# Layer-norm hand-off between stages: ordering of normalisation, weight splits and transposes, plus a longer warm-up

A Trainium2 kernel in Tile, reviewed for correctness before it was run.

## The reference

~~~python
import math
import jax, jax.numpy as jnp
from jax import lax
import numpy as np
D_MODEL = 2048
BATCH = 1
SEQ = 256
DEPTH = 1
N_BRANCH = 4
BRANCH_WIDTH = D_MODEL // 4
ROPE_THETA = 500000.0
Q_BLOCK = 128
NORM_EPS = 1e-5
DIFF_HEADS = 4
DIFF_HEAD_DIM = BRANCH_WIDTH // (2 * DIFF_HEADS)
DIFF_V_DIM = 2 * DIFF_HEAD_DIM
DIFF_ROT = DIFF_HEAD_DIM // 4
GLA_HEADS = 4
GLA_DK = BRANCH_WIDTH // 2 // GLA_HEADS
GLA_DV = BRANCH_WIDTH // GLA_HEADS
GLA_GATE_RANK = 16
GLA_TAU = 16.0
GLA_CHUNK = 64
MLA_HEADS = 4
MLA_NOPE = 128
MLA_ROPE = 64
MLA_V = BRANCH_WIDTH // MLA_HEADS
MLA_Q_RANK = 384
MLA_KV_RANK = 128
SSD_HEADDIM = 64
SSD_INNER = BRANCH_WIDTH
SSD_HEADS = SSD_INNER // SSD_HEADDIM
SSD_GROUPS = 2
SSD_STATE = 128
SSD_CONV = 4
SSD_CONV_DIM = SSD_INNER + 2 * SSD_GROUPS * SSD_STATE
SSD_CHUNK = 128
D_FF = 256 * ((8 * D_MODEL // 3 + 255) // 256)
ALPHA = (2 * DEPTH) ** 0.25
BETA = (8 * DEPTH) ** -0.25
IN_SPLITS = [
    DIFF_HEADS * 2 * DIFF_HEAD_DIM, DIFF_HEADS * 2 * DIFF_HEAD_DIM, DIFF_HEADS * DIFF_V_DIM,
    GLA_HEADS * GLA_DK, GLA_HEADS * GLA_DK, GLA_HEADS * GLA_DV, GLA_GATE_RANK, BRANCH_WIDTH,
    MLA_Q_RANK, MLA_KV_RANK, MLA_ROPE,
    SSD_INNER, SSD_CONV_DIM, SSD_HEADS,
    N_BRANCH * D_MODEL,
]
N_IN = sum(IN_SPLITS)
kernel_name = "hybrid_diff_gla_mla_ssd_macaron_deepnorm"
def split_cols(t, sizes):
    return jnp.split(t, [int(i) for i in np.cumsum(sizes)[:-1]], axis=-1)
def layer_norm(x, g, b):
    xf = x.astype(jnp.float32)
    mu = jnp.mean(xf, axis=-1, keepdims=True)
    xc = xf - mu
    var = jnp.mean(xc * xc, axis=-1, keepdims=True)
    return (xc * lax.rsqrt(var + NORM_EPS) * g + b).astype(x.dtype)
def rms_norm(x, g):
    xf = x.astype(jnp.float32)
    return (xf * lax.rsqrt(jnp.mean(xf * xf, axis=-1, keepdims=True) + NORM_EPS) * g).astype(x.dtype)
def swiglu(h, w_gu, w_down):
    gate, up = jnp.split(h @ w_gu, 2, axis=-1)
    return (jax.nn.silu(gate) * up) @ w_down
def rope_tables(positions, rot_dim):
    inv = ROPE_THETA ** (-jnp.arange(0, rot_dim, 2, dtype=jnp.float32) / rot_dim)
    ang = positions.astype(jnp.float32)[..., None] * inv
    return jnp.cos(ang), jnp.sin(ang)
def apply_rope(x, cos, sin):
    x1, x2 = jnp.split(x, 2, axis=-1)
    return jnp.concatenate([x1 * cos - x2 * sin, x1 * sin + x2 * cos], axis=-1).astype(x.dtype)
def partial_rope(x, cos, sin, rot):
    return jnp.concatenate([apply_rope(x[..., :rot], cos, sin), x[..., rot:]], axis=-1)
def causal_softmax_attend(q, k, v, scale):
    bsz, m, nh, s, dk = q.shape
    nb = s // Q_BLOCK
    q_blocks = jnp.moveaxis(q.reshape(bsz, m, nh, nb, Q_BLOCK, dk), 3, 0)
    key_pos = jnp.arange(s)
    def one_block(args):
        qb, i = args
        sc = jnp.einsum('bmhqd,bmhkd->bmhqk', qb, k).astype(jnp.float32) * scale
        q_pos = i * Q_BLOCK + jnp.arange(Q_BLOCK)
        sc = jnp.where(q_pos[:, None] >= key_pos[None, :], sc, -jnp.inf)
        p = jax.nn.softmax(sc, axis=-1).astype(v.dtype)
        return jnp.einsum('bmhqk,bhkd->bmhqd', p, v)
    o = lax.map(one_block, (q_blocks, jnp.arange(nb)))
    return jnp.moveaxis(o, 0, 3).reshape(bsz, m, nh, s, v.shape[-1])
def chunk_scan(decay, inc):
    def step(state, xs):
        d, u = xs
        return (d * state + u).astype(state.dtype), state
    _, prev = lax.scan(step, jnp.zeros_like(inc[0]), (decay, inc))
    return prev
def diff_attention_branch(q, k, v, lam_params, subln_g, cos, sin, layer):
    bsz, s, _ = q.shape
    q = q.reshape(bsz, s, DIFF_HEADS, 2, DIFF_HEAD_DIM).transpose(0, 3, 2, 1, 4)
    k = k.reshape(bsz, s, DIFF_HEADS, 2, DIFF_HEAD_DIM).transpose(0, 3, 2, 1, 4)
    c, sn = cos[:, None, None], sin[:, None, None]
    q = partial_rope(q, c, sn, DIFF_ROT)
    k = partial_rope(k, c, sn, DIFF_ROT)
    v = v.reshape(bsz, s, DIFF_HEADS, DIFF_V_DIM).transpose(0, 2, 1, 3)
    o = causal_softmax_attend(q, k, v, DIFF_HEAD_DIM ** -0.5)
    lam_init = 0.8 - 0.6 * math.exp(-0.3 * layer)
    lp = lam_params.astype(jnp.float32)
    lam = jnp.exp(jnp.sum(lp[0] * lp[1])) - jnp.exp(jnp.sum(lp[2] * lp[3])) + lam_init
    o = o[:, 0] - lam.astype(o.dtype) * o[:, 1]
    o = rms_norm(o, subln_g) * (1.0 - lam_init)
    return o.transpose(0, 2, 1, 3).reshape(bsz, s, BRANCH_WIDTH)
def gla_branch(q, k, v, g_low, r, w_gate2, b_gate, norm_g):
    bsz, s, _ = q.shape
    nc = s // GLA_CHUNK
    def heads(t, d):
        return t.reshape(bsz, s, GLA_HEADS, d).transpose(0, 2, 1, 3).reshape(bsz, GLA_HEADS, nc, GLA_CHUNK, d)
    g = jax.nn.log_sigmoid((g_low @ w_gate2 + b_gate).astype(jnp.float32)) / GLA_TAU
    qc = heads(q, GLA_DK) * GLA_DK ** -0.5
    kc = heads(k, GLA_DK)
    vc = heads(v, GLA_DV)
    b = jnp.cumsum(heads(g, GLA_DK), axis=3)
    b_last = b[:, :, :, -1:, :]
    q_t = qc * jnp.exp(b)
    k_t = kc * jnp.exp(-b)
    mask = jnp.tril(jnp.ones((GLA_CHUNK, GLA_CHUNK), dtype=bool))
    att = jnp.where(mask, jnp.einsum('bhnid,bhnjd->bhnij', q_t, k_t), 0.0)
    o_intra = jnp.einsum('bhnij,bhnje->bhnie', att, vc)
    inc = jnp.einsum('bhnjd,bhnje->bhnde', kc * jnp.exp(b_last - b), vc)
    decay = jnp.swapaxes(jnp.exp(b_last), -1, -2)
    prev = jnp.moveaxis(chunk_scan(jnp.moveaxis(decay, 2, 0), jnp.moveaxis(inc, 2, 0)), 0, 2)
    o = o_intra + jnp.einsum('bhnid,bhnde->bhnie', q_t, prev)
    o = rms_norm(o, norm_g).reshape(bsz, GLA_HEADS, s, GLA_DV).transpose(0, 2, 1, 3).reshape(bsz, s, BRANCH_WIDTH)
    return (o * jax.nn.silu(r)).astype(q.dtype)
def mla_branch(c_q, c_kv, k_r, cos, sin, q_norm_g, w_uq, kv_norm_g, w_ukv):
    bsz, s, _ = c_q.shape
    q = (rms_norm(c_q, q_norm_g) @ w_uq).reshape(bsz, s, MLA_HEADS, MLA_NOPE + MLA_ROPE)
    q = jnp.concatenate([q[..., :MLA_NOPE], apply_rope(q[..., MLA_NOPE:], cos[:, :, None], sin[:, :, None])], axis=-1)
    kv = (rms_norm(c_kv, kv_norm_g) @ w_ukv).reshape(bsz, s, MLA_HEADS, MLA_NOPE + MLA_V)
    k_nope, v = kv[..., :MLA_NOPE], kv[..., MLA_NOPE:]
    k_rope = jnp.broadcast_to(apply_rope(k_r, cos, sin)[:, :, None, :], (bsz, s, MLA_HEADS, MLA_ROPE))
    k = jnp.concatenate([k_nope, k_rope], axis=-1)
    o = causal_softmax_attend(q.transpose(0, 2, 1, 3)[:, None], k.transpose(0, 2, 1, 3)[:, None],
                              v.transpose(0, 2, 1, 3), (MLA_NOPE + MLA_ROPE) ** -0.5)[:, 0]
    return o.transpose(0, 2, 1, 3).reshape(bsz, s, BRANCH_WIDTH)
def causal_depthwise_conv(x, w, b):
    kw, ch = w.shape
    out = lax.conv_general_dilated(x, w[:, None, :].astype(x.dtype), window_strides=(1,), padding=[(kw - 1, 0)],
                                   dimension_numbers=('NWC', 'WIO', 'NWC'), feature_group_count=ch)
    return out + b
def ssd_chunked(x, dt, a, bm, cm):
    bsz, s, nh, p = x.shape
    g, n = bm.shape[-2:]
    hg = nh // g
    nc = s // SSD_CHUNK
    xdt = (x * dt[..., None]).reshape(bsz, nc, SSD_CHUNK, g, hg, p)
    a_cum = jnp.cumsum((dt * a).reshape(bsz, nc, SSD_CHUNK, g, hg), axis=2)
    bc = bm.reshape(bsz, nc, SSD_CHUNK, g, n)
    cc = cm.reshape(bsz, nc, SSD_CHUNK, g, n)
    mask = jnp.tril(jnp.ones((SSD_CHUNK, SSD_CHUNK), dtype=bool))[:, :, None, None]
    seg = a_cum[:, :, :, None] - a_cum[:, :, None, :]
    lmat = jnp.exp(jnp.where(mask, seg, -jnp.inf))
    cb = jnp.einsum('bnigs,bnjgs->bnijg', cc, bc)
    y_diag = jnp.einsum('bnijg,bnijgh,bnjghp->bnighp', cb, lmat, xdt)
    decay_states = jnp.exp(a_cum[:, :, -1:] - a_cum)
    inc = jnp.einsum('bnjgs,bnjgh,bnjghp->bnghps', bc, decay_states, xdt)
    chunk_decay = jnp.exp(a_cum[:, :, -1])[..., None, None]
    prev = jnp.moveaxis(chunk_scan(jnp.moveaxis(chunk_decay, 1, 0), jnp.moveaxis(inc, 1, 0)), 0, 1)
    y_off = jnp.einsum('bnigs,bnghps,bnigh->bnighp', cc, prev, jnp.exp(a_cum))
    return (y_diag + y_off).reshape(bsz, s, nh, p)
def ssd_branch(z, xbc, dt, conv_w, conv_b, dt_bias, a_log, d_skip, norm_g):
    bsz, s, _ = z.shape
    xbc = jax.nn.silu(causal_depthwise_conv(xbc, conv_w, conv_b))
    xs, bm, cm = split_cols(xbc, [SSD_INNER, SSD_GROUPS * SSD_STATE, SSD_GROUPS * SSD_STATE])
    xs = xs.reshape(bsz, s, SSD_HEADS, SSD_HEADDIM)
    dt = jax.nn.softplus((dt + dt_bias).astype(jnp.float32))
    a = -jnp.exp(a_log.astype(jnp.float32))
    y = ssd_chunked(xs, dt, a, bm.reshape(bsz, s, SSD_GROUPS, SSD_STATE), cm.reshape(bsz, s, SSD_GROUPS, SSD_STATE))
    y = y + d_skip[:, None] * xs
    y = (y.reshape(bsz, s, SSD_INNER) * jax.nn.silu(z)).reshape(bsz, s, SSD_GROUPS, SSD_INNER // SSD_GROUPS)
    y = rms_norm(y, norm_g.reshape(SSD_GROUPS, SSD_INNER // SSD_GROUPS)).reshape(bsz, s, SSD_INNER)
    return y.astype(z.dtype)
def hybrid_mixer(h, layer, cos_d, sin_d, cos_m, sin_m, w_in, b_gate, diff_lambda, diff_subln_g,
                 gla_w_gate2, gla_b_gate, gla_norm_g, mla_q_norm_g, mla_w_uq, mla_kv_norm_g, mla_w_ukv,
                 ssd_conv_w, ssd_conv_b, ssd_dt_bias, ssd_a_log, ssd_d, ssd_norm_g, w_branch, w_out):
    bsz, s, _ = h.shape
    (a_q, a_k, a_v, b_q, b_k, b_v, b_glow, b_r, c_q, c_kv, c_kr,
     d_z, d_xbc, d_dt, gate_logits) = split_cols(h @ w_in, IN_SPLITS)
    o_a = diff_attention_branch(a_q, a_k, a_v, diff_lambda, diff_subln_g, cos_d, sin_d, layer)
    o_b = gla_branch(b_q, b_k, b_v, b_glow, b_r, gla_w_gate2, gla_b_gate, gla_norm_g)
    o_c = mla_branch(c_q, c_kv, c_kr, cos_m, sin_m, mla_q_norm_g, mla_w_uq, mla_kv_norm_g, mla_w_ukv)
    o_d = ssd_branch(d_z, d_xbc, d_dt, ssd_conv_w, ssd_conv_b, ssd_dt_bias, ssd_a_log, ssd_d, ssd_norm_g)
    gates = jax.nn.sigmoid((gate_logits + b_gate).astype(jnp.float32)).astype(h.dtype)
    gates = gates.reshape(bsz, s, N_BRANCH, D_MODEL)
    outs = (o_a, o_b, o_c, o_d)
    merged = gates[:, :, 0] * (o_a @ w_branch[0])
    for i in range(1, N_BRANCH):
        merged = merged + gates[:, :, i] * (outs[i] @ w_branch[i])
    return merged @ w_out
def setup_inputs(seed: int = 0) -> dict:
    key = jax.random.key(seed)
    ks = jax.random.split(key, 32)
    f32 = jnp.float32
    def nrm(k, shape, fan_in, gain=1.0):
        return jax.random.normal(k, shape, f32) * (gain * fan_in ** -0.5)
    def gain(k, shape):
        return 1.0 + 0.02 * jax.random.normal(k, shape, f32)
    def small(k, shape):
        return 0.02 * jax.random.normal(k, shape, f32)
    x = jax.random.normal(ks[0], (BATCH, SEQ, D_MODEL), f32)
    positions = (jax.random.randint(ks[1], (BATCH, 1), 0, 4096) + jnp.arange(SEQ)[None, :]).astype(jnp.int32)
    dt0 = jnp.exp(jax.random.uniform(ks[22], (DEPTH, SSD_HEADS), f32, math.log(1e-3), math.log(1e-1)))
    return {
        "x": x,
        "positions": positions,
        "ln_g": gain(ks[2], (DEPTH, 3, D_MODEL)),
        "ln_b": small(ks[3], (DEPTH, 3, D_MODEL)),
        "ffn1_w_gu": nrm(ks[4], (DEPTH, D_MODEL, 2 * D_FF), D_MODEL),
        "ffn1_w_down": nrm(ks[5], (DEPTH, D_FF, D_MODEL), D_FF, BETA),
        "ffn2_w_gu": nrm(ks[6], (DEPTH, D_MODEL, 2 * D_FF), D_MODEL),
        "ffn2_w_down": nrm(ks[7], (DEPTH, D_FF, D_MODEL), D_FF, BETA),
        "w_in": nrm(ks[8], (DEPTH, D_MODEL, N_IN), D_MODEL),
        "b_gate": small(ks[9], (DEPTH, N_BRANCH * D_MODEL)),
        "diff_lambda": 0.1 * jax.random.normal(ks[10], (DEPTH, 4, DIFF_HEAD_DIM), f32),
        "diff_subln_g": gain(ks[11], (DEPTH, DIFF_V_DIM)),
        "gla_w_gate2": nrm(ks[12], (DEPTH, GLA_GATE_RANK, GLA_HEADS * GLA_DK), GLA_GATE_RANK),
        "gla_b_gate": small(ks[13], (DEPTH, GLA_HEADS * GLA_DK)),
        "gla_norm_g": gain(ks[14], (DEPTH, GLA_DV)),
        "mla_q_norm_g": gain(ks[15], (DEPTH, MLA_Q_RANK)),
        "mla_w_uq": nrm(ks[16], (DEPTH, MLA_Q_RANK, MLA_HEADS * (MLA_NOPE + MLA_ROPE)), MLA_Q_RANK),
        "mla_kv_norm_g": gain(ks[17], (DEPTH, MLA_KV_RANK)),
        "mla_w_ukv": nrm(ks[18], (DEPTH, MLA_KV_RANK, MLA_HEADS * (MLA_NOPE + MLA_V)), MLA_KV_RANK),
        "ssd_conv_w": jax.random.uniform(ks[19], (DEPTH, SSD_CONV, SSD_CONV_DIM), f32, -SSD_CONV ** -0.5, SSD_CONV ** -0.5),
        "ssd_conv_b": small(ks[20], (DEPTH, SSD_CONV_DIM)),
        "ssd_dt_bias": dt0 + jnp.log(-jnp.expm1(-dt0)),
        "ssd_a_log": jnp.log(jax.random.uniform(ks[23], (DEPTH, SSD_HEADS), f32, 1.0, 16.0)),
        "ssd_d": gain(ks[24], (DEPTH, SSD_HEADS)),
        "ssd_norm_g": gain(ks[25], (DEPTH, SSD_INNER)),
        "w_branch": nrm(ks[26], (DEPTH, N_BRANCH, BRANCH_WIDTH, D_MODEL), BRANCH_WIDTH),
        "w_out": nrm(ks[27], (DEPTH, D_MODEL, D_MODEL), D_MODEL, BETA),
    }
def reference(x, positions, ln_g, ln_b, ffn1_w_gu, ffn1_w_down, ffn2_w_gu, ffn2_w_down, w_in, b_gate,
              diff_lambda, diff_subln_g, gla_w_gate2, gla_b_gate, gla_norm_g, mla_q_norm_g, mla_w_uq,
              mla_kv_norm_g, mla_w_ukv, ssd_conv_w, ssd_conv_b, ssd_dt_bias, ssd_a_log, ssd_d, ssd_norm_g,
              w_branch, w_out):
    cos_d, sin_d = rope_tables(positions, DIFF_ROT)
    cos_m, sin_m = rope_tables(positions, MLA_ROPE)
    h = x
    for l in range(DEPTH):
        h = layer_norm(ALPHA * h + 0.5 * swiglu(h, ffn1_w_gu[l], ffn1_w_down[l]), ln_g[l, 0], ln_b[l, 0])
        mix = hybrid_mixer(h, l, cos_d, sin_d, cos_m, sin_m, w_in[l], b_gate[l], diff_lambda[l], diff_subln_g[l],
                           gla_w_gate2[l], gla_b_gate[l], gla_norm_g[l], mla_q_norm_g[l], mla_w_uq[l],
                           mla_kv_norm_g[l], mla_w_ukv[l], ssd_conv_w[l], ssd_conv_b[l], ssd_dt_bias[l],
                           ssd_a_log[l], ssd_d[l], ssd_norm_g[l], w_branch[l], w_out[l])
        h = layer_norm(ALPHA * h + mix, ln_g[l, 1], ln_b[l, 1])
        h = layer_norm(ALPHA * h + 0.5 * swiglu(h, ffn2_w_gu[l], ffn2_w_down[l]), ln_g[l, 2], ln_b[l, 2])
    return h
_first_inputs = setup_inputs
def setup_inputs(seed=0):
    import zlib
    import numpy as np
    out = dict(_first_inputs(seed))
    spreads = {}
    factors = {'b_gate': 8.0,
     'diff_subln_g': 8.0,
     'gla_w_gate2': 3.673,
     'gla_b_gate': 8.0,
     'gla_norm_g': 8.0,
     'mla_q_norm_g': 8.0,
     'mla_kv_norm_g': 8.0,
     'ssd_conv_b': 5.724,
     'ssd_a_log': 5.652,
     'ssd_d': 8.0,
     'ssd_norm_g': 8.0}
    for name, (base, spread) in spreads.items():
        noise = np.random.default_rng([zlib.crc32(name.encode()), seed]).standard_normal(out[name].shape)
        drawn = base * np.exp(spread * noise) if base else spread * noise
        out[name] = __import__('jax').numpy.asarray(drawn.astype(out[name].dtype))
    for name, factor in factors.items():
        out[name] = (out[name] * factor).astype(out[name].dtype)
    return out
_narrow_inputs = setup_inputs
def setup_inputs(seed=0):
    out = dict(_narrow_inputs(seed))
    wider = {'diff_subln_g': 6.44,
     'gla_b_gate': 4.89,
     'gla_norm_g': 9.47,
     'ssd_dt_bias': 11.43,
     'ssd_a_log': 12.0,
     'ssd_d': 12.0,
     'ssd_norm_g': 5.52}
    for name, times in wider.items():
        mean = out[name].mean()
        out[name] = (mean + times * (out[name] - mean)).astype(out[name].dtype)
    return out
_drawn_inputs = setup_inputs
def setup_inputs(seed=0):
    import zlib
    import numpy as np
    out = dict(_drawn_inputs(seed))
    spreads = {}
    factors = {'ssd_d': 3.678}
    for name, (base, spread) in spreads.items():
        noise = np.random.default_rng([zlib.crc32(name.encode()), seed]).standard_normal(out[name].shape)
        drawn = base * np.exp(spread * noise) if base else spread * noise
        out[name] = __import__('jax').numpy.asarray(drawn.astype(out[name].dtype))
    for name, factor in factors.items():
        out[name] = (out[name] * factor).astype(out[name].dtype)
    return out
~~~

## The kernel before

This version passed the check below.

Parts that the change does not touch are left out, as marked.

~~~python
import math
from contextlib import ExitStack
import concourse.bass as bass
import concourse.tile as tile
from concourse import mybir
from concourse._compat import with_exitstack
F32 = mybir.dt.float32
F32R = mybir.dt.float32r
BF16 = mybir.dt.bfloat16
I32 = mybir.dt.int32
U32 = mybir.dt.uint32
AF = mybir.ActivationFunctionType
ALU = mybir.AluOpType
AX = mybir.AxisListType.X
PSUM = bass.MemoryType.PSUM
DRAM = bass.MemoryType.DRAM
P = 128
D = 2048
T = 2
DFF = 5632
NBLK = DFF // 256
EPS = 1e-5
ALPHA = 2.0 ** 0.25
PI = math.pi
C_ID, C_MLE, C_MGT, C_CM, C_CUM, C_SUF, C_GM, C_IND, C_INV = 0, 128, 256, 384, 640, 768, 896, 1024, 1026
C_END = 1026 + 40
R_LAM, R_SUB, R_GN, R_SN, R_D, R_DTB, R_AL, R_GB, R_QN, R_KN = 0, 256, 384, 512, 1024, 1032, 1040, 1048, 1304, 1688
R_END = 1816
B_XS, B_BC, B_Z, B_DQ, B_DK, B_DV, B_GQK, B_GV, B_GR = range(9)
MIX_STEPS = 3
WAIT = ((3, 4, 5, 6), (4, 5, 6, 7))
WARM = 9
def two_pi_parts(scale, bits, n):
    from fractions import Fraction
    pi = Fraction(314159265358979323846264338327950288419716939937510582097494459230781640628620899, 10 ** 80)
    rest = 2 * pi * scale
    out = []
    for _ in range(n - 1):
        e = math.floor(math.log2(float(rest)))
        q = Fraction(2) ** (e - bits + 1)
        part = (rest // q) * q
        out.append(float(part))
        rest -= part
    out.append(float(rest))
    return out
class Layer:
    def __init__(self, ctx, tc, a, out):
        self.ctx, self.tc, self.nc, self.a, self.out = ctx, tc, tc.nc, a, out
        self.bg = []
        self.later = []
        self.between = []
        self.steps = 0
        self.hl2 = None
        self.hold = None
        self.nchunk = 0
    def pool(self, name, side="right", bufs=1, **kw):
        return self.tc.tile_pool(name=name, bufs=bufs, side=side, reuse_waits="tile", **kw)
    def after(self, ins, prev):
        if prev is not None:
            order = mybir.DependencyInfo(mybir.DependencyClass.NoSync, mybir.DependencyReason.DATA)
            self.tc.add_manual_dep(ins.ins, prev.ins.name, order, reason="order")
    def split(self, src, n, name, step=None, into=None):
        nc = self.nc
        if into is not None:
            hi, lo = into(f"{name}_hi"), into(f"{name}_lo")
            self.split_to(src, hi, lo)
            return hi, lo
        k = self.nchunk
        self.nchunk += 1
        if self.hl2 is not None and k % 10 >= 4:
            p, b = self.hl2, 6
        else:
            p, b = self.hl, 4
        hi = p.tile([P, 1024], F32R, tag="whi", bufs=b, name=f"{name}_hi")
        lo = p.tile([P, 1024], F32R, tag="wlo", bufs=b, name=f"{name}_lo")
        for c in range(0, n, step or n):
            c = slice(c, c + (step or n))
            nc.scalar.copy(hi[:, c], src[:, c])
            self.after(nc.vector.tensor_tensor(lo[:, c], src[:, c], hi[:, c].bitcast(F32), op=ALU.subtract), self.hold)
        return hi, lo
    def load_split(self, w, name, into=None):
        nc = self.nc
        nk, n = w.shape[1], w.shape[2]
        raw = self.rawp.tile([P, 2048], F32, tag="raw", bufs=3, name=f"{name}_raw")
        per = max(1, 1024 // n) if into is None else 1
        parts = []
        step = None
        if self.fine:
            step = n
            for c in range(nk):
                nc.sync.dma_start(raw[:, c * n : (c + 1) * n], w[:, c])
                if c < 2 and self.between:
                    self.between.pop(0)()
            self.fine -= 1
        else:
            nc.sync.dma_start(raw[:, : nk * n], w.rearrange("p k n -> p (k n)"))
        for c in range(0, nk, per):
            m = min(per, nk - c)
            hi, lo = self.split(raw[:, c * n : (c + m) * n], m * n, f"{name}_{c}", step, into)
            if self.between:
                self.between.pop(0)()
            for j in range(m):
                parts.append((hi[:, j * n : (j + 1) * n], lo[:, j * n : (j + 1) * n]))
        return parts
    def mm3(self, ps, xh, xl, wh, wl, start, stop):
# ... lines 106 to 109 left out
    def gemm(self, name, ws, x, evac, lag=0, tail=0, pre=None, parts=None, ahead=None):
        n = ws[0].shape[2]
        G = len(ws)
        ps = [self.acc.tile([P, 512], F32, tag="acc", bufs=4, name=f"{name}_ps{t}") for t in range(T)]
        parts = parts or {}
        def mms(g, t):
            nk = ws[g].shape[1]
            for k in range(nk):
                xh, xl = x(g, k, t)
                wh, wl = parts[g][k]
                self.mm3(ps[t][:, :n], xh, xl, wh, wl, g == 0 and k == 0, g == G - 1 and k == nk - 1)
            if g == G - 1:
                if ahead is not None and t == 0:
                    ahead(t)
                evac(t, ps[t][:, :n])
                if ahead is not None and t == 1:
                    ahead(t)
            due = [f for c, f in self.later if c == 1]
# ... lines 128 to 131 left out
        for g in range(G):
# ... lines 133 to 136 left out
            mms(g, 0)
            cur = lag if g < G - 1 else 0
            if tail and G - tail <= g < G - 1:
                cur = g - (G - tail) + 1
            while g1 <= g - cur:
# ... lines 142 to 153 left out
    def tick(self):
        n = self.steps
        while n > 0 and self.bg:
            try:
                if next(self.bg[0]) == "full":
# ... lines 159 to 168 left out
    def gen(self, name):
        return self.genp.tile([P, 512], F32, tag="gen", bufs=4, name=name)
    def x_tiles(self, name):
        return (
            self.xp.tile([P, 512], F32R, tag="xh", bufs=8, name=f"{name}_h"),
            self.xp.tile([P, 512], F32R, tag="xl", bufs=8, name=f"{name}_l"),
        )
    def transpose_split(self, src, name):
        nc = self.nc
        ps = self.gen(f"{name}_tp")
        for j in range(src.shape[1] // P):
            nc.tensor.transpose(ps[:, j * P : (j + 1) * P], src[:, j * P : (j + 1) * P], self.ident)
        return ps
    def split_to(self, ps, hi, lo):
        nc = self.nc
        nc.scalar.copy(hi, ps)
        return nc.vector.tensor_tensor(lo, ps, hi.bitcast(F32), op=ALU.subtract)
    def rstd(self, pool, ms, n, eps, name, scale=None):
        nc = self.nc
        r = pool.tile([P, n], F32, tag=f"rstd{n}", bufs=2, name=name)
        nc.gpsimd.tensor_scalar_add(r, ms, eps)
        nc.gpsimd.tensor_tensor(r, r, self.mhalf[:, :n], op=ALU.pow)
        if scale is not None:
            nc.gpsimd.tensor_scalar_mul(r, r, scale)
        return r
    def load_gb(self, i, tiles):
        nc = self.nc
        self.g_bc, self.b_bc = tiles[:4], tiles[4:]
        for src, dst in (("ln_g", self.g_bc), ("ln_b", self.b_bc)):
            for nb in range(4):
                nc.sync.dma_start(dst[nb], self.a[src][i, nb * 512 : (nb + 1) * 512].partition_broadcast(P))
    def layer_norm(self, name, pool, y, stats, t, xs=None, store=None):
        nc = self.nc
        mv = pool.tile([P, 3], F32, tag="mv", bufs=2, name=f"{name}_mv{t}")
        if xs is not None:
            r = pool.tile([P, 1], F32, tag="rstd1", bufs=2, name=f"{name}_r{t}")
            def first(nb):
                yt = y[t][nb]
                nc.vector.scalar_tensor_tensor(yt, yt, mv[:, 0:1], self.g_bc[nb], op0=ALU.subtract, op1=ALU.mult)
            def second(nb):
                yt = y[t][nb]
                nc.vector.scalar_tensor_tensor(yt, yt, r, self.b_bc[nb], op0=ALU.mult, op1=ALU.add)
            def turn(nb):
                with self.tc.high_priority(4000):
                    xs[nb][t] = self.x_tiles(f"{name}_x{t}_{nb}")
                    ins = self.split_to(self.transpose_split(y[t][nb], f"{name}_{t}_{nb}"), *xs[nb][t])
                    if nb == 1:
                        self.hold = ins
            with self.tc.high_priority(4000), self.tc.manual_schedule(engines={nc.vector.engine}):
                nc.vector.bn_aggr(mv[:, 0:2], stats[t])
                nc.vector.tensor_scalar_add(r, mv[:, 1:2], 4 * EPS)
                nc.gpsimd.tensor_tensor(r, r, self.mhalf[:, :1], op=ALU.pow)
                first(0)
                first(1)
                second(0)
                second(1)
                first(2)
                first(3)
                second(2)
                second(3)
            for nb in range(4):
                self.later.append((WAIT[t][nb], lambda nb=nb: turn(nb)))
                if store is not None:
                    nc.sync.dma_start(store[t][:, nb * 512 : (nb + 1) * 512], y[t][nb])
            return
        nc.vector.bn_aggr(mv[:, 0:2], stats[t])
        r = self.rstd(pool, mv[:, 1:2], 1, 4 * EPS, f"{name}_r{t}")
        nc.gpsimd.tensor_scalar(mv[:, 2:3], mv[:, 0:1], r, -1.0, op0=ALU.mult, op1=ALU.mult)
        own = 3
        for nb in range(own, 4):
            yt = y[t][nb]
            nc.scalar.activation(yt, yt, AF.Identity, scale=r, bias=mv[:, 2:3])
            nc.gpsimd.tensor_tensor(yt, yt, self.g_bc[nb], op=ALU.mult)
        for nb in range(4):
            yt, g, b = y[t][nb], self.g_bc[nb], self.b_bc[nb]
            if nb < own:
                nc.vector.scalar_tensor_tensor(yt, yt, mv[:, 0:1], g, op0=ALU.subtract, op1=ALU.mult)
                nc.vector.scalar_tensor_tensor(yt, yt, r, b, op0=ALU.mult, op1=ALU.add)
            else:
                nc.vector.tensor_tensor(yt, yt, b, op=ALU.add)
            nc.sync.dma_start(store[t][:, nb * 512 : (nb + 1) * 512], yt)
    def xget(self, xs):
        def x(g, k, t):
            hi, lo = xs[g][t]
            return hi[:, k * P : (k + 1) * P], lo[:, k * P : (k + 1) * P]
        return x
    def ffn(self, i, fp, y, stats, xs, wgu, wdn, norm, lag=0, parts=None, ahead=None, pre_gu=None, load_y=None):
# ... lines 256 to 258 left out
        def act_tile(b, what="act"):
            return fp.tile([P, 512], F32, tag=f"act{b}", bufs=1, name=f"{name}_{what}{b}")
        def gu(b):
            pst = [None]
            def evac(t, ps):
                sg = fp.tile([P, 256], F32, tag="sg", bufs=3, name=f"{name}_sg{b}_{t}")
                nc.scalar.activation(sg, ps[:, 0:256], AF.Silu)
                nc.vector.tensor_tensor(sg, sg, ps[:, 256:512], op=ALU.mult)
                def turn():
# ... lines 268 to 274 left out
                    if t == 1:
                        act[b] = act_tile(b)
                        nc.scalar.copy(act[b], p)
                self.later.append((3, turn))
            first = dict(lag=lag, parts=parts, pre=pre_gu) if b == 0 else {}
            self.gemm(f"{name}_gu{b}", [wgu[b, g] for g in range(4)], self.xget(xs), evac, **first)
        for b in range(NBLK):
            gu(b)
            if b == 2 and load_y is not None:
                load_y()
        sp = {}
        def pre(nb, g):
            for j in range(2):
                src = act[2 * g + j]
                hi, lo = self.x_tiles(f"{name}_a{nb}_{g}_{j}")
                nc.scalar.copy(hi, src)
                nc.vector.tensor_tensor(lo, src, hi.bitcast(F32), op=ALU.subtract)
                sp[g, j] = hi, lo
            if nb == 3 and g == 4:
                self.load_gb(i, [act_tile(b, "gb") for b in range(8)])
        def x(g, k, t):
            hi, lo = sp[g, k // 2]
            o = (k % 2) * 256 + t * P
            return hi[:, o : o + P], lo[:, o : o + P]
        for nb in range(4):
            def evac(t, ps, nb=nb):
# ... lines 301 to 303 left out
            self.gemm(
# ... lines 305 to 307 left out
                evac,
                tail=3 if nb == 3 else 0,
                pre=lambda g, nb=nb: pre(nb, g),
                ahead=ahead if nb == 3 else None,
            )
    def residual(self, y, stats, t, nb, ps):
# ... lines 314 to 316 left out
    def rope_tables(self, pool):
        nc = self.nc
        W = 40
        pi_ = pool.tile([P, T], I32, name="pos_i")
        nc.sync.dma_start(pi_, self.a["pos"])
        pf = pool.tile([P, T], F32, name="pos_f")
        nc.vector.tensor_copy(pf, pi_)
        n = T * W
        r = pool.tile([P, T, W], F32, name="rp_r")
        u = pool.tile([P, T, W], F32, name="rp_u")
        m1 = pool.tile([P, T, W], F32, name="rp_m1")
        m2 = pool.tile([P, T, W], F32, name="rp_m2")
# ... lines 329 to 362 left out
    def rope(self, pool, x1, x2, cos, sin, shape, tag, bufs=1):
# ... lines 364 to 368 left out
        for j in range(4):
            f = pool.tile([P, n], F32, tag=f"{tag}{j}", bufs=bufs, name=f"{tag}{j}")
            if len(shape) == 4:
                f = f.rearrange("p (a b c) -> p a b c", a=shape[1], b=shape[2])
            else:
                f = f.rearrange("p (a b) -> p a b", a=shape[1])
            tt.append(f)
        nc.vector.tensor_tensor(tt[0], x1, cos, op=ALU.mult)
        nc.vector.tensor_tensor(tt[1], x2, sin, op=ALU.mult)
        yield
        nc.gpsimd.tensor_tensor(tt[2], x1, sin, op=ALU.mult)
        nc.gpsimd.tensor_tensor(tt[3], x2, cos, op=ALU.mult)
        nc.vector.tensor_tensor(x1, tt[0], tt[1], op=ALU.subtract)
        yield
        nc.vector.tensor_tensor(x2, tt[2], tt[3], op=ALU.add)
        yield
    def softmax(self, pool, ps, nm, K, scale, name):
        nc = self.nc
        s = pool.tile([P, 512], F32, tag="s", bufs=3, name=f"{name}_s").rearrange("p (m k) -> p m k", m=nm)
        mask = self.cmask[:, 256 - K : 256].unsqueeze(1).to_broadcast([P, nm, K])
        nc.vector.scalar_tensor_tensor(s, ps, scale, mask, op0=ALU.mult, op1=ALU.add)
        mx = pool.tile([P, 3, nm], F32, tag=f"mx{nm}", bufs=3, name=f"{name}_mx")
# ... lines 391 to 395 left out
    def to_banks(self, pool, tag, blocks, name, bufs=3, eng=0):
# ... lines 397 to 401 left out
        o = pool.tile([P, n], F32, tag=tag, bufs=bufs, name=f"{name}_o")
        if eng:
            nc.vector.tensor_copy(o, ps[:, :n])
        else:
            nc.scalar.copy(o, ps[:, :n])
        return o
    def o_room(self):
# ... lines 409 to 414 left out
    def head_squares(self, pool, o, name, d=128):
        nc = self.nc
        n = 512 // d
        ms = pool.tile([P, n], F32, tag="ms", bufs=2, name=f"{name}_ms")
        j = pool.tile([P, d], F32, tag="junk", bufs=1, name=f"{name}_j")
# ... lines 420 to 422 left out
    def o_tile(self, name):
        self.o_live += 1
        return self.op.tile([P, 512], F32, tag="o", bufs=6, name=name)
    def mla(self, m):
        nc, gp = self.nc, self.gen
        with self.pool("mla", side="left") as w:
            cq, kv = m["cq"], m["kv"]
            cqh = w.tile([P, 3, 256], F32R, name="cqh")
            cql = w.tile([P, 3, 256], F32R, name="cql")
            ckh = w.tile([P, 256], F32R, name="ckh")
            ckl = w.tile([P, 256], F32R, name="ckl")
            for src, n, col, dst in ((cq, 384, R_QN, (cqh, cql)), (kv, 128, R_KN, (ckh, ckl))):
                ms = w.tile([P, T], F32, tag="ms0", bufs=2, name=f"mla_ms{n}")
                j = w.tile([P, 384], F32, tag="junk0", bufs=2, name=f"mla_j{n}")
# ... lines 437 to 446 left out
                for k in range(0, n // P, 2):
# ... lines 448 to 456 left out
                    if n == P:
                        self.split_to(ps[:, :256], ckh, ckl)
                    else:
                        self.split_to(
                            ps[:, : kk * 256].rearrange("p (k n) -> p k n", k=kk),
                            cqh[:, k : k + kk],
# ... lines 463 to 467 left out
            kr = w.tile([P, 2, T, P], F32, name="kr")
            nc.gpsimd.memset(kr, 0.0)
            for j in range(2):
                nc.scalar.copy(kr[:, j, :, 64 * j : 64 * j + 64], kv[:, :, 128:192])
            krT = self.to_banks(w, "krT", [kr[:, j, t] for j in range(2) for t in range(T)], "krT", bufs=1)
            yield
            uq = self.load_split3(self.a["wuq"], "uq")
            qT = w.tile([P, 4, 256], F32, name="qT")
            qr = w.tile([P, T, 256], F32, name="qr")
            psr = gp("mla_qr")
            for h2 in range(2):
                ps = gp(f"mla_q{h2}")
                for h in range(2):
                    c = (h2 * 2 + h) * P
                    for k in range(3):
# ... lines 483 to 490 left out
                        )
                nc.scalar.copy(qT[:, h2 * 2 : h2 * 2 + 2].rearrange("p a b -> p (a b)"), ps)
                yield
            for t in range(T):
                for k in range(3):
# ... lines 496 to 503 left out
                    )
            nc.scalar.copy(qr.rearrange("p a b -> p (a b)"), psr)
            yield
            (ukh, ukl), = self.load_split(self.a["wukv"].rearrange("p (o n) -> p o n", o=1), "ukv")
            kT = w.tile([P, 4, 256], F32, name="kT")
            v = w.tile([P, T, 512], F32, name="v")
# ... lines 510 to 516 left out
            for t in range(T):
# ... lines 518 to 526 left out
                )
                nc.scalar.copy(v[:, t], ps)
                yield
            q4 = qr.rearrange("p t (h d) -> p t h d", h=4)
# ... lines 531 to 533 left out
            qrT = w.tile([P, 2, 256], F32, name="qrT")
            ps = gp("mla_qrT")
            for hp in range(2):
                for t in range(T):
                    nc.tensor.transpose(
                        ps[:, hp * 256 + t * P : hp * 256 + (t + 1) * P], qr[:, t, hp * P : (hp + 1) * P], self.ident
                    )
            nc.scalar.copy(qrT.rearrange("p a b -> p (a b)"), ps)
            yield
            scale = 192.0 ** -0.5
            outs = []
            for t in range(T):
                K = P * (t + 1)
# ... lines 547 to 549 left out
                rs = w.tile([P, 4], F32, tag="rs", bufs=2, name=f"mla_rs{t}")
                pts = []
                for h0 in range(0, 4, nm):
# ... lines 553 to 569 left out
                    blocks = [s[:, j, k * P : (k + 1) * P] for j in range(nm) for k in range(t + 1)]
                    pts.append(self.to_banks(w, "pT", blocks, f"mla_p{t}_{h0}", eng=1))
                    yield
                po = gp(f"mla_po{t}")
# ... lines 574 to 588 left out
                )
                outs.append(o)
                yield
            self.o["mla"] = outs
# ... lines 593 to 597 left out
    def diff(self, blk):
        nc, gp = self.nc, self.gen
        with self.pool("diff", side="left") as w:
            row = self.row
            lam = w.tile([P, 8], F32, name="lam")
            pr = w.tile([P, 128], F32, name="lampr")
# ... lines 604 to 607 left out
            nc.vector.tensor_scalar_add(lam[:, 4:5], lam[:, 3:4], -(0.8 - 0.6 * math.exp(0.0)))
            nc.vector.tensor_tensor(lam[:, 5:6], lam[:, 4:5], lam[:, 2:3], op=ALU.subtract)
            yield
            T_ = []
            for name, src in (("q", blk[B_DQ]), ("k", blk[B_DK])):
# ... lines 613 to 616 left out
                xT = w.tile([P, 4, 256], F32, name=f"d{name}T")
                for h2 in range(2):
                    ps = gp(f"diff_{name}{h2}")
                    for h in range(2):
                        for t in range(T):
# ... lines 622 to 624 left out
                            )
                    nc.scalar.copy(xT[:, h2 * 2 : h2 * 2 + 2].rearrange("p a b -> p (a b)"), ps)
                    yield
                T_.append(xT)
            qT, kT = T_
            v = blk[B_DV]
            outs = []
            for t in range(T):
                K = P * (t + 1)
# ... lines 634 to 637 left out
                for h0 in range(0, 4, nm):
# ... lines 639 to 651 left out
                    for m in range(2):
                        ps = pss[m].rearrange("p (m k) -> p m k", m=nm)
                        sr.append(self.softmax(w, ps, nm, K, 0.125, f"diff{t}_{h0}_{m}"))
                        yield
                    (s0, r0), (s1, r1) = sr
# ... lines 657 to 664 left out
                    blocks = [s0[:, j, k * P : (k + 1) * P] for j in range(nm) for k in range(t + 1)]
                    pts.append(self.to_banks(w, "pT", blocks, f"diff_p{t}_{h0}"))
                    yield
                po = gp(f"diff_po{t}")
# ... lines 669 to 684 left out
                self.head_norm(w, o4, r, row[:, R_SUB : R_SUB + P], t, f"diff{t}")
                outs.append(o)
                yield
            self.o["diff"] = outs
    def gla(self, blk, sm):
        nc, gp = self.nc, self.gen
        row = self.row
        with self.pool("gla", side="left") as w:
            qk, v, rr = blk[B_GQK], blk[B_GV], blk[B_GR]
            with self.pool("glaa", side="left") as wa:
                w2 = wa.tile([16, 256], F32, name="gla_w2")
# ... lines 696 to 699 left out
                gT = wa.tile([16, 256], F32, name="gla_gT")
                nc.scalar.copy(gT, ps[:16, :256])
                ps = gp("gla_g")
                for t in range(T):
                    nc.tensor.matmul(ps[:, t * 256 : (t + 1) * 256], gT[:, t * P : (t + 1) * P], w2, start=True, stop=True)
                ls = w.tile([P, T, 256], F32, name="gla_ls")
                e = wa.tile([P, T, 256], F32, name="gla_e")
# ... lines 707 to 715 left out
                nc.scalar.activation(e, e, AF.Ln, bias=1.0)
                nc.vector.scalar_tensor_tensor(ls, ls, 0.0, e, op0=ALU.min, op1=ALU.subtract)
                yield
                qt = wa.tile([P, T, 256], F32, name="gla_qt")
                kt = wa.tile([P, T, 256], F32, name="gla_kt")
                kd = w.tile([P, T, 256], F32, name="gla_kd")
                for t in range(T):
# ... lines 723 to 725 left out
                    eb = wa.tile([P, 3, 256], F32, tag="gla_eb", bufs=2, name=f"gla_eb{t}")
# ... lines 727 to 741 left out
                dec = w.tile([P, 2, 4], F32, name="gla_decay")
# ... lines 743 to 745 left out
                for name, src in (("q", qt), ("k", kt)):
# ... lines 747 to 752 left out
                    o = w.tile([P, 2, 256], F32, name=f"gla_{name}T")
                    nc.scalar.copy(o.rearrange("p a b -> p (a b)"), ps)
                    tr.append(o)
                    yield
                qT, kT = tr
            S = []
            for c in range(3):
# ... lines 760 to 769 left out
                s = w.tile([P, 2, P], F32, name=f"gla_S{c}")
                for hp in range(2):
                    for j in range(2):
                        pp = slice(64 * j, 64 * j + 64)
                        src = ps[pp, hp * 256 + j * P : hp * 256 + (j + 1) * P]
                        if c == 0:
                            nc.scalar.copy(s[pp, hp], src)
                        else:
                            nc.vector.scalar_tensor_tensor(
                                s[pp, hp], S[-1][pp, hp], dec[pp, hp, c : c + 1], src, op0=ALU.mult, op1=ALU.add
                            )
                S.append(s)
                yield
            with self.pool("glab", side="left") as wb:
                sr = wb.tile([P, T, 512], F32, name="gla_sr")
# ... lines 785 to 789 left out
                for t in range(T):
                    att = wb.tile([P, 4, P], F32, tag="gla_at", bufs=2, name=f"gla_att{t}")
# ... lines 792 to 850 left out
                    nc.vector.tensor_tensor(o, o, sr[:, t], op=ALU.mult)
                    outs.append(o)
                    yield
            self.o["gla"] = outs
    def ssd(self, blk, sm):
        nc, gp = self.nc, self.gen
        row = self.row
        with self.pool("ssd", side="left") as w:
            x = w.tile([P, T, 8], F32, name="dt_x")
# ... lines 860 to 862 left out
            e = w.tile([P, T, 8], F32, name="dt_e")
            nc.scalar.activation(e, x, AF.Abs)
            nc.scalar.activation(e, e, AF.Exp, scale=-1.0)
            s = w.tile([P, T, 8], F32, name="dt_s")
# ... lines 867 to 870 left out
            s2 = w.tile([P, T, 8], F32, name="dt_s2")
            nc.vector.tensor_tensor(s2, s, s, op=ALU.mult)
            q = w.tile([P, T, 8], F32, name="dt_q")
# ... lines 874 to 879 left out
            dt = w.tile([P, T, 8], F32, name="dt")
            nc.vector.scalar_tensor_tensor(dt, x, 0.0, q, op0=ALU.max, op1=ALU.add)
            ea = w.tile([P, 8], F32, name="ssd_ea")
            nc.scalar.activation(ea, row[:, R_AL : R_AL + 8], AF.Exp)
            dA = w.tile([P, T, 8], F32, name="ssd_dA")
# ... lines 885 to 888 left out
            with self.pool("ssda", side="left") as wa:
                xc = [(wa if j < 2 else w).tile([P, 2, 256], F32, name=f"ssd_xc{j}") for j in range(4)]
                for j in range(4):
                    src = blk[B_XS] if j < 2 else blk[B_BC]
                    ps = gp(f"ssd_xT{j}")
                    for i in range(2):
# ... lines 895 to 897 left out
                    xp = wa.tile([P, 2, 260], F32, tag="xp", bufs=2, name=f"ssd_xp{j}")
                    nc.gpsimd.memset(xp[:, :, 0:4], 0.0)
                    nc.scalar.copy(xp[:, :, 4:260], ps.rearrange("p (i n) -> p i n", i=2))
                    yield
                    for i in range(2):
# ... lines 903 to 913 left out
                    th = wa.tile([P, 2, 256], F32, tag="th", bufs=2, name=f"ssd_th{j}")
                    nc.scalar.activation(th, xc[j], AF.Tanh)
                    nc.vector.scalar_tensor_tensor(xc[j], th, 1.0, xc[j], op0=ALU.add, op1=ALU.mult)
                    yield
                xs = []
                for t in range(T):
                    xs.append(
                        self.to_banks(
                            w, "xs", [xc[ct // 2][:, ct % 2, t * P : (t + 1) * P] for ct in range(4)], f"ssd_xs{t}", bufs=2
                        )
                    )
# ... lines 925 to 927 left out
            with self.pool("ssdb", side="left") as wb:
                BT, CT = xc[2], xc[3]
                xdt = []
                for t in range(T):
                    xd = wb.tile([P, 512], F32, tag="xdt", bufs=2, name=f"ssd_xdt{t}")
                    nc.vector.tensor_tensor(
                        xd.rearrange("p (h d) -> p h d", h=8),
                        xs[t].rearrange("p (h d) -> p h d", h=8),
                        dt[:, t].unsqueeze(2).to_broadcast([P, 8, 64]),
                        op=ALU.mult,
                    )
                    xdt.append(xd)
                yield
                ps = gp("ssd_dec")
                nc.tensor.matmul(ps[:, 0:8], self.mgt, dA[:, 0], start=True, stop=True)
                nc.tensor.matmul(ps[:, 8:16], self.mle, dA[:, 1], start=True, stop=True)
                dec = wb.tile([P, 16], F32, name="ssd_decay")
                nc.scalar.activation(dec, ps[:, 0:16], AF.Exp)
                xd = wb.tile([P, 512], F32, tag="R", bufs=2, name="ssd_xdd")
# ... lines 947 to 958 left out
                prev = wb.tile([P, 512], F32, name="ssd_prev")
                nc.scalar.copy(prev, ps)
                yield
                z = blk[B_Z]
                outs = []
                for t in range(T):
# ... lines 965 to 968 left out
                    cb = wb.tile([P, 2, P], F32, tag="cb", bufs=1, name=f"ssd_cb{t}")
# ... lines 970 to 977 left out
                    for g in range(2):
                        R = wb.tile([P, 512], F32, tag="R", bufs=2, name=f"ssd_R{t}_{g}").rearrange("p (h n) -> p h n", h=4)
# ... lines 980 to 987 left out
                        L = wb.tile([P, 4, P], F32, tag="L", bufs=2, name=f"ssd_L{t}_{g}")
# ... lines 989 to 1000 left out
                    nc.vector.tensor_tensor(
                        o8,
                        xs[t].rearrange("p (h d) -> p h d", h=8),
                        row[:, R_D : R_D + 8].unsqueeze(2).to_broadcast([P, 8, 64]),
                        op=ALU.mult,
                    )
                    if t == 1:
                        yf = gp("ssd_yoff")
                        for g in range(2):
                            nc.tensor.matmul(
                                yf[:, g * 256 : (g + 1) * 256], CT[:, g, tt], prev[:, g * 256 : (g + 1) * 256], start=True, stop=True
                            )
                        yo = wb.tile([P, 512], F32, tag="zt", bufs=1, name="ssd_yo")
# ... lines 1014 to 1023 left out
                    th = wb.tile([P, 512], F32, tag="zt", bufs=1, name=f"ssd_zt{t}")
# ... lines 1025 to 1032 left out
                    for g in range(2):
# ... lines 1034 to 1036 left out
                        )
                    outs.append(o)
                    yield
            self.o["ssd"] = outs
    def mixer(self, xs, parts, hl_pool):
        nc, a = self.nc, self.a
        x = self.xget(xs)
        with ExitStack() as st:
            cp = st.enter_context(self.pool("mxc"))
            self.op = st.enter_context(self.pool("mxo"))
            pp = st.enter_context(self.pool("mxp"))
            cst = cp.tile([P, C_IND - C_MLE + 2], F32, name="cst")
            nc.sync.dma_start(cst, a["cst"][:, C_MLE : C_IND + 2])
# ... lines 1050 to 1053 left out
            self.row = cp.tile([P, R_END], F32, name="row")
            nc.sync.dma_start(self.row, a["row"].partition_broadcast(P))
            self.cw = cp.tile([P, 40], F32, name="cw")
# ... lines 1057 to 1062 left out
            def project(b, **kw):
                def evac(t, ps):
                    if t == 0:
                        blk[b] = pp.tile([P, T, 512], F32, tag="P", bufs=6, name=f"pj{b}")
                    nc.scalar.copy(blk[b][:, t], ps)
                self.gemm(f"pj{b}", [a["wp"][b, g] for g in range(4)], x, evac, **kw)
            m["cq"] = pp.tile([P, T, 384], F32, name="cq")
            m["kv"] = pp.tile([P, T, 192], F32, name="kv")
            m["sm"] = pp.tile([P, T, 24], F32, name="sm")
            def project_m(b):
                def evac(t, ps):
                    if b == 0:
                        nc.scalar.copy(m["cq"][:, t, 0:300], ps)
                    else:
                        nc.scalar.copy(m["cq"][:, t, 300:384], ps[:, 0:84])
                        nc.scalar.copy(m["kv"][:, t], ps[:, 84:276])
                        nc.scalar.copy(m["sm"][:, t], ps[:, 276:300])
                self.gemm(f"pm{b}", [a["wm"][b, g] for g in range(4)], x, evac)
            self.steps = MIX_STEPS
# ... lines 1082 to 1085 left out
            hl_pool.close()
            ml = st.enter_context(self.pool("mxl", side="left"))
            g_mla = self.mla(m)
            self.bg.append(g_mla)
            project(B_BC)
            project(B_Z)
            g_ssd = self.ssd(blk, m["sm"])
            self.bg.append(g_ssd)
            for b in (B_DQ, B_DK, B_DV):
                project(b)
            g_diff = self.diff(blk)
            self.bg.append(g_diff)
            self.finish(g_mla)
            self.finish_until_ssd(g_ssd)
# ... lines 1100 to 1103 left out
            g_gla = self.gla(blk, m["sm"])
            self.bg.append(g_gla)
            self.finish(g_mla)
            mg = st.enter_context(self.pool("mxg"))
            mp = st.enter_context(self.pool("mxm"))
            merged = [[mg.tile([P, 512], F32, name=f"mg{t}_{nb}") for nb in range(4)] for t in range(T)]
            gate = {}
            def gates(i, nb):
                bg = mp.tile([P, 512], F32, tag="bg", bufs=2, name=f"bg{i}_{nb}")
                nc.sync.dma_start(bg, a["b_gate"][i * D + nb * 512 : i * D + (nb + 1) * 512].partition_broadcast(P))
                gt = mp.tile([P, T, 512], F32, tag="gate", bufs=2, name=f"gate{i}_{nb}")
# ... lines 1115 to 1119 left out
            def branch(i, j, nb, ob):
                def evac(t, ps):
                    if j == 0:
                        nc.vector.scalar_tensor_tensor(
                            merged[t][nb], gate[nb][:, t], 1.0, ps, op0=ALU.add, op1=ALU.mult
                        )
                    else:
                        nc.vector.scalar_tensor_tensor(
                            gate[nb][:, t], gate[nb][:, t], 1.0, ps, op0=ALU.add, op1=ALU.mult
# ... lines 1129 to 1134 left out
            def to_mT(nb, wait):
                def turn(t):
                    mT[nb][t] = self.x_tiles(f"mT{nb}_{t}")
                    self.split_to(self.transpose_split(merged[t][nb], f"mT{nb}_{t}"), *mT[nb][t])
                for t in range(T):
                    self.later.append((wait, lambda t=t: turn(t)))
            order = ((2, "mla", g_mla), (3, "ssd", g_ssd), (0, "diff", g_diff), (1, "gla", g_gla))
            for j, (i, name, gen_) in enumerate(order):
# ... lines 1143 to 1146 left out
                for t in range(T):
                    ps = self.transpose_split(self.o[name][t], f"oT{i}_{t}")
                    hi = ml.tile([P, 512], F32R, tag="oh", bufs=2, name=f"oh{i}_{t}")
                    lo = ml.tile([P, 512], F32R, tag="ol", bufs=2, name=f"ol{i}_{t}")
                    self.split_to(ps, hi, lo)
                    ob.append((hi, lo))
                    self.o_live -= 1
# ... lines 1154 to 1175 left out
    def run(self):
# ... lines 1177 to 1182 left out
        self.acc = ent(tc.tile_pool(name="acc", bufs=4, space=PSUM))
        self.genp = ent(tc.tile_pool(name="genp", bufs=4, space=PSUM))
        dp = ent(tc.tile_pool(name="dp", bufs=1, space=DRAM))
        self.fine = 4
        self.ident = cp.tile([P, P], F32, name="ident")
        self.inv = cp.tile([P, 40], F32, name="inv")
        self.sin = cp.tile([P, T, 40], F32, name="sin")
        self.cos = cp.tile([P, T, 40], F32, name="cos")
        self.mhalf = cp.tile([P, 4], F32, name="mhalf")
        h1d = dp.tile([T, P, D], F32, name="h1d")
        with self.pool("warm") as wp:
            zero = wp.tile([P, 512], BF16, name="zero")
# ... lines 1195 to 1208 left out
        def y_tiles(yp, name):
            y = [[yp.tile([P, 512], F32, name=f"{name}{t}_{nb}") for nb in range(4)] for t in range(T)]
            stats = [yp.tile([P, 4, 6], F32, tag=f"st{t}", bufs=2, name=f"{name}st{t}") for t in range(T)]
# ... lines 1212 to 1219 left out
        with self.pool("ya") as yp, self.pool("fa") as fp:
            tags = iter(range(8, 16))
            p_parts, p_ahead = self.loader(
                "pj0",
                [a["wp"][B_XS, g] for g in range(4)],
                lambda name: fp.tile([P, 512], F32R, tag=f"act{next(tags)}", bufs=1, name=name),
# ... lines 1226 to 1228 left out
            def load_x(g, k, n):
                raw = fp.tile([P, 512], F32, tag=f"act{12 + 2 * g + k // 2 if k != 1 else 20}", bufs=1, name=f"x0_{g}_{k}")
# ... lines 1231 to 1266 left out
        with self.pool("yb") as yp:
            y, stats = y_tiles(yp, "yb")
            y_load(y, h1d)
            with self.pool("gb") as gp:
                f_parts, f_ahead = self.loader(
                    "f2_gu0", [a["wgu2"][0, g] for g in range(4)], lambda name: gp.tile([P, 512], F32R, name=name)
                )
                self.load_gb(1, [gp.tile([P, 512], F32, name=f"gb{j}") for j in range(8)])
# ... lines 1275 to 1282 left out
                stats = [yp.tile([P, 4, 6], F32, tag=f"st{t}", bufs=2, name=f"ycst{t}") for t in range(T)]
# ... lines 1284 to 1308 left out
def layout(inp):
# ... lines 1310 to 1318 left out
    def tiles(w, n):
        K, N = w.shape
# ... lines 1321 to 1360 left out
def build(nc, arrays):
    ins = {
        k: nc.dram_tensor(f"in_{k}", v.shape, mybir.dt.from_np(v.dtype), kind="ExternalInput").ap()
        for k, v in arrays.items()
    }
    out = nc.dram_tensor("out_h", (T, P, D), F32, kind="ExternalOutput").ap()
# ... lines 1367 to 1377 left out
~~~

## The change

The version shortens the critical path where a layer norm feeds the next stage's first matmuls. For the second row tile, only columns 0 to 1023 are normalised at once. The normalisation of the other half is traced after the first two blocks have been transposed and split, so the Vector engine can serve weight splits and early operands first. Scheduling edges on both ScalarE and VectorE (`hold`, `last_lo`) keep part of this order, and the number of warm-up matmuls rises from 9 to 13.

~~~diff
--- before.py
+++ after.py
@@ -28,9 +28,9 @@
 R_END = 1816
 B_XS, B_BC, B_Z, B_DQ, B_DK, B_DV, B_GQK, B_GV, B_GR = range(9)
 MIX_STEPS = 3
 WAIT = ((3, 4, 5, 6), (4, 5, 6, 7))
-WARM = 9
+WARM = 13
 def two_pi_parts(scale, bits, n):
     from fractions import Fraction
     pi = Fraction(314159265358979323846264338327950288419716939937510582097494459230781640628620899, 10 ** 80)
     rest = 2 * pi * scale
@@ -50,9 +50,9 @@
         self.later = []
         self.between = []
         self.steps = 0
         self.hl2 = None
-        self.hold = None
+        self.hold = None, None
         self.nchunk = 0
     def pool(self, name, side="right", bufs=1, **kw):
         return self.tc.tile_pool(name=name, bufs=bufs, side=side, reuse_waits="tile", **kw)
     def after(self, ins, prev):
@@ -74,10 +74,12 @@
         hi = p.tile([P, 1024], F32R, tag="whi", bufs=b, name=f"{name}_hi")
         lo = p.tile([P, 1024], F32R, tag="wlo", bufs=b, name=f"{name}_lo")
         for c in range(0, n, step or n):
             c = slice(c, c + (step or n))
-            nc.scalar.copy(hi[:, c], src[:, c])
-            self.after(nc.vector.tensor_tensor(lo[:, c], src[:, c], hi[:, c].bitcast(F32), op=ALU.subtract), self.hold)
+            ins = nc.scalar.copy(hi[:, c], src[:, c])
+            self.last_lo = nc.vector.tensor_tensor(lo[:, c], src[:, c], hi[:, c].bitcast(F32), op=ALU.subtract)
+            self.after(ins, self.hold[0])
+            self.after(self.last_lo, self.hold[1])
         return hi, lo
     def load_split(self, w, name, into=None):
         nc = self.nc
         nk, n = w.shape[1], w.shape[2]
@@ -180,10 +182,10 @@
             nc.tensor.transpose(ps[:, j * P : (j + 1) * P], src[:, j * P : (j + 1) * P], self.ident)
         return ps
     def split_to(self, ps, hi, lo):
         nc = self.nc
-        nc.scalar.copy(hi, ps)
-        return nc.vector.tensor_tensor(lo, ps, hi.bitcast(F32), op=ALU.subtract)
+        h = nc.scalar.copy(hi, ps)
+        return h, nc.vector.tensor_tensor(lo, ps, hi.bitcast(F32), op=ALU.subtract)
     def rstd(self, pool, ms, n, eps, name, scale=None):
         nc = self.nc
         r = pool.tile([P, n], F32, tag=f"rstd{n}", bufs=2, name=name)
         nc.gpsimd.tensor_scalar_add(r, ms, eps)
@@ -201,32 +203,50 @@
         nc = self.nc
         mv = pool.tile([P, 3], F32, tag="mv", bufs=2, name=f"{name}_mv{t}")
         if xs is not None:
             r = pool.tile([P, 1], F32, tag="rstd1", bufs=2, name=f"{name}_r{t}")
+            x0 = []
             def first(nb):
                 yt = y[t][nb]
-                nc.vector.scalar_tensor_tensor(yt, yt, mv[:, 0:1], self.g_bc[nb], op0=ALU.subtract, op1=ALU.mult)
+                return nc.vector.scalar_tensor_tensor(
+                    yt, yt, mv[:, 0:1], self.g_bc[nb], op0=ALU.subtract, op1=ALU.mult
+                )
             def second(nb):
                 yt = y[t][nb]
                 nc.vector.scalar_tensor_tensor(yt, yt, r, self.b_bc[nb], op0=ALU.mult, op1=ALU.add)
+            def ordered():
+                st = ExitStack()
+                st.enter_context(self.tc.high_priority(4000))
+                st.enter_context(self.tc.manual_schedule(engines={nc.vector.engine}))
+                return st
+            def half(b, *prev):
+                ins = first(b)
+                for p in prev:
+                    self.after(ins, p)
+                ins = first(b + 1)
+                second(b)
+                second(b + 1)
+                return ins
             def turn(nb):
+                xs[nb][t] = self.x_tiles(f"{name}_x{t}_{nb}")
+                ps = self.transpose_split(y[t][nb], f"{name}_{t}_{nb}")
                 with self.tc.high_priority(4000):
-                    xs[nb][t] = self.x_tiles(f"{name}_x{t}_{nb}")
-                    ins = self.split_to(self.transpose_split(y[t][nb], f"{name}_{t}_{nb}"), *xs[nb][t])
-                    if nb == 1:
-                        self.hold = ins
-            with self.tc.high_priority(4000), self.tc.manual_schedule(engines={nc.vector.engine}):
+                    h, l = self.split_to(ps, *xs[nb][t])
+                if t == 1 and nb == 0:
+                    x0.append(l)
+                if t == 1 and nb == 1:
+                    with ordered():
+                        half(2, self.last_lo, *x0)
+                    self.hold = h, l
+            with ordered():
                 nc.vector.bn_aggr(mv[:, 0:2], stats[t])
                 nc.vector.tensor_scalar_add(r, mv[:, 1:2], 4 * EPS)
                 nc.gpsimd.tensor_tensor(r, r, self.mhalf[:, :1], op=ALU.pow)
-                first(0)
-                first(1)
-                second(0)
-                second(1)
-                first(2)
-                first(3)
-                second(2)
-                second(3)
+                ins = half(0)
+                if t == 0:
+                    half(2)
+                else:
+                    self.hold = None, ins
             for nb in range(4):
                 self.later.append((WAIT[t][nb], lambda nb=nb: turn(nb)))
                 if store is not None:
                     nc.sync.dma_start(store[t][:, nb * 512 : (nb + 1) * 512], y[t][nb])
~~~

## The check

The check is the build for the chip, then a run in the instruction-level simulator with its race detector on. The run must end, and the outputs must be finite and agree with the reference within bounds. The ways it can end:

A. it passes
B. a data race: two accesses to the same memory (SBUF, PSUM or DRAM) that nothing orders, a PSUM bank conflict among them
C. a semaphore race: a wait that different increments can meet, or an increment or clear that is not ordered with a wait and can change what the wait sees
D. deadlock or hang: instructions wait on each other for ever, whether the build finds the cycle, the simulator stops, or the run times out
E. NaN or inf turns up in an output or on the way
F. wrong values: finite, but they differ from the reference by more than the check allows
G. a read of memory that was never written or still holds another tile's data, or an access out of bounds
H. the build refuses the kernel: no space, an operand or instruction that the hardware rules do not allow, or a check of the builder such as low-precision accumulation
I. the chip stops the program with an error

## The review, before the run

**Normalised rows, their readers and the store (least trust).** For `xs is not None`, the old code traced all eight `first`/`second` operations before the loop that queues turns and issues stores. The new code does that only for `t == 0`. For `t == 1` it runs `half(0)`, sets `self.hold = None, ins` and falls into the loop. `half(2, self.last_lo, *x0)` runs later, inside `turn(1)`, from `self.later`.

The loop still contains `nc.sync.dma_start(store[t][:, nb * 512 : (nb + 1) * 512], y[t][nb])` for all four `nb`. For `t == 1`, `nb` 2 and 3, this DMA is traced before `first(2)`, `first(3)`, `second(2)` and `second(3)`. Dependencies follow trace order. The DMA therefore waits only for the residual writes, and the later in-place normalisation gets a write-after-read wait on the DMA. Nothing races, but the stored bytes are the values before normalisation.

**Who uses that store.** The visible xs-path candidate is the first norm. `h1d` is a DRAM tile, and `y_load(y, h1d)` fills the mixer's residual tiles in pool `yb`. The shown lines offer no other writer of `h1d`, and the call itself is left out.

If `store` is `h1d`, rows 128–255, columns 1024–2047 of h1 are wrong: a quarter of the tensor. The `4 * EPS` implies y is twice the reference sum, about 2·1.189·x plus the FFN term. Its spread is then about 2.4 or more where the normalised value has about 1. The residual is too large by that factor, and it also distorts the row statistics of the second norm. Everything stays finite. The error is far larger than the rounding that the hi/lo splits are built to remove.

**Matmul operands.** For `t == 1` the counts are 4, 5, 6, 7, so the turns run in order. `turn(1)` issues `half(2)` before `turn(2)` and `turn(3)` read `y[1][2]` and `y[1][3]`. The mixer's direct input is right; only the stored copy is stale.

**Lifetime of late operands.** `mv` and `r` have two buffers for two row tiles. In the first norm `g_bc`/`b_bc` sit in `act0` to `act7`, while the third preloaded projection part uses `act8` to `act15` of the same pool. In the second norm they sit in `gb` beside the third preloaded gate/up part. Those parts are consumed by the same gemm that runs `turn(1)`, and if that gemm is called inside the block, the pool should still be open. The next `load_gb` comes long after.

**Scheduling edges.** Each `after` points from a newly traced instruction to an earlier one: splits to `hold`, and `first(2)` to `last_lo` and `x0`. No cycle appears. `after` accepts `None`. `last_lo` is not initialised, but ordinary weight splits in the first FFN set it well before any `turn(1)`. The edges pair scalar with scalar and vector with vector.

**Slots.** `xh`/`xl` have 8 buffers and keep the same allocation order. Tile `xs[1][1]` is the sixth new one, so it needs only operands of earlier down-projection groups released. Those readers are traced earlier. Moving the transposes out of high priority alters timing, not data dependencies.

**split_to's return.** It is now a pair. The visible callers either ignore it or unpack `h, l`; `split` with `into` ignores it.

**Race, PSUM, numerics.** No manual semaphore is added. The `gen` PSUM tile is still read by ScalarE and VectorE under tracked dependencies. Per-element arithmetic keeps its order: subtract and gain, then scale and bias. `WARM = 13` adds warm-up work; its body is not shown, and nothing visible makes it a risk.

**Remaining doubt.** `manual_schedule` now holds an instruction with an edge to an ordinary vector split. The old block already waited on ordinary vector statistics, so this should build.

Chances: A 4%, B 1%, C 1%, D 4%, E 1%, F 85%, G 2%, H 2%, I 0%.

Forecast: F

## The result

The version gave wrong values.

~~~text
output 0 (1, 256, 2048): relative error 1.698e-01 (under 2e-2 is asked for); farthest at (0, 145, 1581): -1.7573529481887817 for -0.28708434104919434
~~~

## Why

**The fault.** In the `xs is not None` branch of `layer_norm`, the new code normalises only half of the second row tile at once:

- `ins = half(0)` runs for both tiles.
- `if t == 0:` leads to `half(2)`. For `t == 1` the other arm, `self.hold = None, ins`, normalises nothing.

The loop after it is unchanged. For all four `nb` it traces `nc.sync.dma_start(store[t][:, nb * 512 : (nb + 1) * 512], y[t][nb])`. The missing half runs later, when the deferred turn reaches `half(2, self.last_lo, *x0)`.

For `t == 1`, the order of the accesses to `y[1][2]` and `y[1][3]` is:

1. The residual sums are written.
2. The store DMA reads them.
3. `first(2)`, `first(3)`, `second(2)` and `second(3)` overwrite them in place.

Tile derives dependencies from trace order. The DMA waits only for step 1, and step 3 waits for the DMA. Every access is ordered, so the race detector has nothing to report, but the DRAM copy holds sums from before normalisation. The columns of `nb` 0 and 1, and all of `t == 0`, are stored after their arithmetic.

`h1d` is the only DRAM tile in the shown lines. It has the `[T, P, D]` shape that `store[t][:, ...]` indexes, and `y_load(y, h1d)` reads it back as the next residual. The next stage's matmul operands are right, because `turn(1)` normalises before `turn(2)` and `turn(3)` transpose.

**The message.** Row 145 lies in 128–255, so it belongs to `t == 1`. Column 1581 lies in 1536–2047, so it is `nb == 3`. The farthest element is inside the quarter that was stored too early. The values are finite, because an unnormalised sum is an ordinary number. The wrong half also enters the row statistics of the second norm, so columns 0–1023 of those rows are disturbed too.

**Repair.** None is shown. The smallest one supported by the code, not run:

- In the loop, issue the DMA only if `store is not None` and (`t == 0` or `nb < 2`).
- In `turn`, directly after `half(2, self.last_lo, *x0)`, issue the same two DMAs for columns 1024–1535 and 1536–2047 if `store is not None`.

That would cure the cause: the stores would then take a read-after-write dependency on `second(2)` and `second(3)`. `y_load(y, h1d)` should still come later in the trace. It stands in the `yb` block, after the `with` over `ya` and `fa`. The deferred half needs `y`, apparently from `ya`, and the gains from `fa`. The call that runs `turn(1)` is left out, so this order has to be confirmed in the full code.

**No part in it.** `WARM = 13`, the pair returned by `split_to`, the `hold` and `last_lo` edges, and the transposes leaving high priority do not touch what the DMA reads.

**Not settled.** The calls that pass `store` and the body of `y_load` are left out, so it is inferred that the first norm stores to `h1d` and that the next residual is read back from it. Whether the second norm also stores is not shown. The size 1.698e-01 has not been derived, and no run isolates the store from the other edits.

## On a chip

Yes: the same ordering would send the unnormalised half to DRAM on a chip, giving finite wrong results with no error. This rests on the code's trace order; no chip run is shown.

## The review in hindsight

The forecast was right in letter and cause. The deciding step was to go past the rewritten arithmetic to the unchanged loop below it and ask what the store reads: "For `t == 1`, `nb` 2 and 3, this DMA is traced before `first(2)`, `first(3)`, `second(2)` and `second(3)`." It then separated the two consumers of `y[1][2]` and `y[1][3]`: the transposes, which stay correct, and the stored copy, which does not. It also explained why no race would be reported. The tool's farthest element falls in the rows and columns the review named.

One point stayed open. The review said of the pool that it "should still be open" for the late half if the gemm is called inside the block. The printed lines do not settle this: they show that the `yb` block follows the `ya`/`fa` block, but the call that runs `turn(1)` is left out. This did not affect the forecast.

## What to carry to other kernels

When a change postpones an in-place computation, list every reader of the buffer, including stores in lines the change does not touch, and check that each reader that needs the result is still traced after the last write. A framework that orders accesses by trace order makes a misplaced reader safe from races and wrong in value, so the race detector will not find it. Where a result has several consumers, check each one: correct matmul operands say nothing about the copy sent to DRAM.
